# A change to a kernel

A Trainium2 kernel in raw Bass. Each change is traced through the code before it is run; then its result is given, and at the end why.

## The inputs

From the reference program:

~~~python
D_MODEL = 1024
BATCH = 1
SEQ = 512
DEPTH = 1
HEAD_DIM = 64
D_ATTN = D_MODEL // 2
D_RWKV = D_MODEL - D_ATTN
N_Q_HEADS = D_ATTN // HEAD_DIM
N_KV_HEADS = max(1, N_Q_HEADS // 4)
Q_PER_KV = N_Q_HEADS // N_KV_HEADS
D_KV = N_KV_HEADS * HEAD_DIM
WINDOW = 128
BLOCK = 128
N_BUCKETS = 32
MAX_DISTANCE = 128
N_RWKV_HEADS = D_RWKV // HEAD_DIM
LORA_DECAY = 64
LORA_ICLR = 64
LORA_GATE = 128
RWKV_COLS = 3 * D_RWKV + LORA_DECAY + LORA_ICLR + LORA_GATE
RWKV_SPLITS = (D_RWKV, 2 * D_RWKV, 3 * D_RWKV, 3 * D_RWKV + LORA_DECAY, 3 * D_RWKV + LORA_DECAY + LORA_ICLR)
D_IN = D_ATTN + 2 * D_KV + RWKV_COLS
D_FF = 4 * D_MODEL
CONV_WIDTH = 3
NORM_EPS = 1e-6
GN_EPS = 64e-5
NEG_INF = -1e30
DEPTH_2 = 2
ROT_DIM = HEAD_DIM // 4
ROPE_THETA = 500000.0
Q_BLOCK = 128
EPS = 1e-6
FOX_HEADS = D_MODEL // (2 * HEAD_DIM)
FOX_WIDTH = FOX_HEADS * HEAD_DIM
FOX_FGATE_BIAS = 3.0
DIFF_V_DIM = 2 * HEAD_DIM
DIFF_HEADS = D_MODEL // (2 * DIFF_V_DIM)
DSA_NOPE = HEAD_DIM - ROT_DIM
def setup_inputs(seed=0):
    out = dict(first_inputs(seed))
    for name, value in second_inputs(seed + 1).items():
        if name != "x":
            out[name + "_2"] = value
    return out
def setup_inputs(seed=0):
    import zlib
    import numpy as np
    out = dict(_drawn_inputs(seed))
    spreads = {}
    factors = {'norm_mix_post': 2.691,
     'norm_ffn_pre': 2.943,
     'norm_ffn_post': 3.988,
     'sinks': 4.297,
     'ln_x_g': 3.039,
     'attn_norm_2': 3.798,
     'ffn_norm_2': 4.288,
     'final_norm_2': 2.848,
     'ev_fgate_b_2': 5.496,
     'ev_lambda_q1_2': 3.653,
     'ev_lambda_k1_2': 2.684,
     'ev_subln_2': 7.25,
     'od_kv_norm_2': 8.0,
     'ffn_conv_b_2': 4.213}
    for name, (base, spread) in spreads.items():
        noise = np.random.default_rng([zlib.crc32(name.encode()), seed]).standard_normal(out[name].shape)
        drawn = base * np.exp(spread * noise) if base else spread * noise
        out[name] = __import__('jax').numpy.asarray(drawn.astype(out[name].dtype))
    for name, factor in factors.items():
        out[name] = (out[name] * factor).astype(out[name].dtype)
    return out
~~~

## The kernel

This version passes the check below. Parts that the changes do not touch are left out, as marked.

~~~python
from contextlib import ExitStack, contextmanager
import math
import numpy as np
import concourse.bass as bass
from concourse import mybir
ALU = mybir.AluOpType
ACT = mybir.ActivationFunctionType
AX = mybir.AxisListType
F32 = mybir.dt.float32
F32R = mybir.dt.float32r
P = 128
D = 1024
KD = D // P
S = 512
NT = S // P
HD = 64
NH = 8
# ... lines 18 to 85 left out
class Signal:
    def __init__(self, handle):
        self.h, self.n = handle, 0
    def by(self, ins):
        ins.then_inc(self.h, 1)
        self.n += 1
        return ins
class Chain:
    def __init__(self, eng, signal, turn=None):
        self.eng, self.s, self.turn = eng, signal, turn
    def __call__(self, ins):
        self.s.by(ins)
        self.eng.wait_ge(self.s.h, self.s.n if self.turn is None else self.turn + self.s.n)
# ... lines 99 to 102 left out
def _program(nc, a, out, whole):
    names = [0]
    def sb(ctx, name, shape, dt=F32, side=None):
        names[0] += 1
        tile = ctx.enter_context(nc.sbuf_tensor(f"{name}_{names[0]}", shape, dt, side=side))
        rest = -(-4 * math.prod(shape[1:]) // 32) * 32 % 128
        if rest:
            names[0] += 1
            ctx.enter_context(nc.sbuf_tensor(f"pad_{names[0]}", [P, (128 - rest) // 4], F32, side=side))
        return tile
    here, stale, clear = [], [], []
    def sig(name, kept=False):
        names[0] += 1
        h = clear.pop() if clear and not kept else whole.enter_context(nc.semaphore(f"{name}_{names[0]}"))
        if not kept:
            here.append(h)
        return Signal(h)
    @contextmanager
    def stage(params=None):
# ... lines 122 to 125 left out
            def _(pool):
                for h in old:
                    pool.sem_clear(h)
                if params:
                    params(pool)
# ... lines 131 to 134 left out
    bank = [banks[:, i, :] for i in range(8)]
    scratch = nc.dram_tensor("scratch", (NH, RLEN), F32, kind="Internal").ap()
    forgets = nc.dram_tensor("forgets", (NH, S), F32, kind="Internal").ap()
    whole.enter_context(nc.sbuf_tensor("first_pad", [P, 24], F32))
    xT = sb(whole, "xT", [P, KD, S])
    cst = sb(whole, "cst", [P, 3 * P])
    ident, ones, pair = (cst[:, i * P:(i + 1) * P] for i in range(3))
# ... lines 142 to 147 left out
    def open_feed():
        feed["scope"] = ExitStack()
        feed["hi"], feed["lo"] = (sb(feed["scope"], n, [P, KD, S], F32R, "right") for n in ("xhi", "xlo"))
        feed["acc"], feed["rs"] = (sb(feed["scope"], n, [P, S], F32, "right")[:, :] for n in ("acc", "rs"))
# ... lines 152 to 171 left out
    RAW, CUT, AHEAD = 2, 4, 2
    LOADED = RAW + AHEAD
# ... lines 174 to 177 left out
    w_hi, w_lo, w_used = (sig(n, True) for n in ("w_hi", "w_lo", "w_used"))
    def rows(w, r0, nr, c0, nc_=P):
        return w[r0:r0 + nr * P, bass.ds(c0, nc_)].rearrange("(k p) n -> p k n", p=P)
    def tile_of(w, c0, r0=0, nr=KD):
        return lambda slot: [(slot[:, 0:nr, :], rows(w, r0, nr, c0))]
# ... lines 183 to 187 left out
    wd, wod = a["od_w_in_2"][0], a["od_w_out_2"][0]
# ... lines 189 to 193 left out
    in_ev = [tile_of(we, c0) for c0 in [1544, 2056] + [2568 + 128 * m for m in range(4)] + [o + 128 * m for m in range(1, 4) for o in (1544, 2056)]
             + [1536] + [1024 + 128 * m for m in range(4)] + [o + 128 * m for m in range(4) for o in (0, 512)]]
    in_od = [tile_of(wd, 656 + 128 * m) for m in range(2)] + [twice(wd, 916), tile_of(wd, 912)] \
        + [tile_of(wd, 128 * m) for m in range(4)] + [twice(wd, 640), tile_of(wd, 512)] \
        + [tile_of(wd, 980 + 128 * m) for m in range(12)]
    def up_slots(w, ff, first, pairs):
        return [tile_of(w, o + 128 * (first + m)) for m in range(pairs) for o in (0, ff)]
    def down_slots(w, first, parts):
        return [tile_of(w, 128 * m, 128 * (first + k), n) for m in range(KD) for k, n in parts]
    PARTS1 = [(0, 8), (8, 8)]
    PARTS2 = [(0, 6), (6, 6), (12, 5), (17, 5)]
    plan = list(in1) + [tile_of(wo1, 128 * m) for m in range(8)]
    for ch in range(2):
        plan += up_slots(wu1, FF1, 16 * ch, 16) + down_slots(wd1, 16 * ch, PARTS1)
# ... lines 208 to 214 stand in the diff
        if s >= len(plan):
            return
        if s >= RAW:
            sp.wait_ge(w_lo.h, s - RAW + 1)
        for dst, src in plan[s](raw[s % RAW]):
            sp.dma_start(dst, src).then_inc(loaded[s % RAW].h, 16)
# ... lines 221 to 224 left out
    height = [plan[s_](raw[s_ % RAW])[0][0].shape[1] for s_ in range(len(plan))]
    def split_hi(act, s):
        if s >= len(plan):
            return
        act.wait_ge(loaded[s % RAW].h, arrived[s])
        if s >= CUT:
            act.wait_ge(w_used.h, s - CUT + 1)
        n = height[s]
        w_hi.by(act.activation(whi[s % CUT][:, 0:n, :], raw[s % RAW][:, 0:n, :], ACT.Copy))
    def lower(pool, b, c, n):
        return pool.tensor_tensor(wlo[c][:, 0:n, :], raw[b][:, 0:n, :], whi[c][:, 0:n, :].bitcast(F32), ALU.subtract)
    def split_lo(pool, s):
        if s >= len(plan):
            return
        pool.wait_ge(w_hi.h, s + 1)
        w_lo.by(lower(pool, s % RAW, s % CUT, height[s]))
    def three_passes(pe, acc, b, n, hi, lo, first, last, ready=None):
        for k in range(n):
            if ready:
                pe.wait_ge(ready.h, k + 1)
            pe.matmul(acc, whi[b][:, k, :], hi(k), start=first and k == 0, stop=False)
            pe.matmul(acc, whi[b][:, k, :], lo(k), start=False, stop=False)
            mm = pe.matmul(acc, wlo[b][:, k, :], hi(k), start=False, stop=last and k == n - 1)
        return mm
    act_chain, dve_chain = sig("act_chain", True), sig("dve_chain", True)
    def cst_dma(sp, dst, name, signal, rows_=P):
# ... lines 251 to 286 left out
    def setup():
        with ExitStack() as ctx:
            xin = sb(ctx, "xin", [P, NT, D])
            prow = sb(ctx, "prow", [P, P])
            sq = sb(ctx, "sq", [P, 2, S])
            hi, lo, acc = feed["hi"], feed["lo"], feed["acc"]
            s_x, s_p, turned, taken, packed = sig("s_x"), sig("s_p", True), sig("turned"), sig("taken"), sig("packed")
            squared, summed, uppered = sig("squared"), sig("summed"), sig("uppered")
# ... lines 295 to 301 left out
            def _(sp):
                sp.dma_start(cst[:, :], a["cst"][:, 0:3 * P]).then_inc(s_x.h, 16)
                sp.dma_start(xin[:, :, :], a["x"][0].rearrange("(t p) d -> p t d", p=P)).then_inc(s_x.h, 16)
                for s in range(LOADED):
                    load(sp, s)
            @block.tensor
            def _(pe):
                pe.wait_ge(s_p.h, 16 * len(rows_of))
                pe.wait_ge(s_x.h, 32)
                pe.transpose(bank[7][:, 0:NROW], prow[0:NROW, :], ident[0:NROW, 0:NROW]).then_inc(packed.h, 1)
                for k in range(KD):
# ... lines 313 to 316 left out
                    mm.then_inc(turned.h, 1)
            @block.vector
            def _(dve):
                dve.wait_ge(packed.h, 1)
                dve.tensor_copy(pcol[:, :], bank[7][:, 0:NROW]).then_inc(taken.h, 1)
                for k in range(KD + 1):
                    if k < KD:
                        dve.wait_ge(turned.h, k + 1)
                        dve.tensor_copy(xT[:, k, :], bank[k][:, :]).then_inc(taken.h, 1)
                    if k >= 1:
                        dve.wait_ge(taken.h, k + 1)
                        dve.wait_ge(uppered.h, k)
                        dve.scalar_tensor_tensor(lo[:, k - 1, :], xT[:, k - 1, :], col("norm_mix_pre", k - 1), hi[:, k - 1, :].bitcast(F32),
                                                 ALU.mult, ALU.subtract)
                    if k >= 2:
                        dve.wait_ge(squared.h, k)
                        if k >= 3:
                            dve.wait_ge(summed.h, k - 2)
                        dve.tensor_tensor(acc, acc, sq[:, (k - 1) % 2, :], ALU.add).then_inc(summed.h, 1)
            @block.scalar
            def _(act):
                for k in range(KD):
                    act.wait_ge(taken.h, k + 2)
                    act.activation(hi[:, k, :], xT[:, k, :], ACT.Identity, scale=col("norm_mix_pre", k)).then_inc(uppered.h, 1)
                    if k >= 3:
                        act.wait_ge(summed.h, k - 2)
                    act.activation(sq[:, k % 2, :] if k else acc, xT[:, k, :], ACT.Square).then_inc(squared.h, 1)
                for s in range(AHEAD):
                    split_hi(act, s)
    class Rstd:
# ... lines 347 to 351 left out
        def sums(self, pe, q, tile):
            for t in range(NT):
                x = t * self.n + q
                mm = pe.matmul(bank[self.base][:, x:x + 1], tile[:, t * P:(t + 1) * P], ones[:, 0:1], start=True, stop=True)
            return mm
# ... lines 357 to 367 left out
        def dve(self, dve):
            dve.wait_ge(self.ready.h, 1)
# ... lines 370 to 375 left out
    def norm(src, n, width, eps, finish, groups=1):
        with ExitStack() as ctx:
            sq = sb(ctx, "sq", [P, n, S])
            squared, added = sig("squared"), sig("added")
# ... lines 380 to 383 left out
            def _(act):
                for k in range(n):
                    squared.by(act.activation(sq[:, k, :], src(k), ACT.Square))
                rs.act(act)
            @block.tensor
            def _(pe):
                for q in range(groups):
                    if per > 1:
                        pe.wait_ge(added.h, (q + 1) * (per - 1))
                    else:
                        pe.wait_ge(squared.h, q + 1)
                    mm = rs.sums(pe, q, sq[:, q * per, :])
                rs.ready.by(mm)
                rs.pe(pe)
# ... lines 398 to 502 left out
        def __init__(self, ctx, cosT, sinT, banks_=(4, 5, 6)):
# ... lines 504 to 538 left out
    def project(n, dst, lead=None, side=None, post=None, before=None):
        s0 = state["s"]
# ... lines 541 to 546 left out
        with ExitStack() as ctx:
            def pool_part(pool):
# ... lines 549 to 560 left out
            def _(sp):
                side.sp(sp)
                for m in range(n):
                    load(sp, s0 + LOADED + m)
# ... lines 565 to 618 left out
    def project_out(oT, scale, mixed=None, make_side=None, nk=KD, halves=None):
        s0, n = state["s"], KD
        free, moved, uppered, squared, summed = (sig(x) for x in ("free", "moved", "uppered", "squared", "summed"))
        with ExitStack() as ctx:
            hi, lo = halves or (sb(ctx, "hi", [P, nk, S], F32R), sb(ctx, "lo", [P, nk, S], F32R))
            sq, acc = sb(ctx, "sq", [P, 2, S]), feed["acc"]
            lead = None if halves else Cut(oT, hi, lo, nk)
            side = make_side(ctx) if make_side else None
            def pool_part(pool):
                for m in range(n):
                    split_lo(pool, s0 + m + AHEAD)
            block = ctx.enter_context(stage(pool_part))
            @block.sync
            def _(sp):
                if side:
                    side.sp(sp)
                for m in range(n):
                    load(sp, s0 + LOADED + m)
# ... lines 637 to 687 left out
    def ffn(w_up, ff, w_down, conv, first, pairs, parts, func, add, acc_to, make_lead=None, tail=None):
# ... lines 689 to 901 left out
        def __init__(self, ctx, rows_, turned, widest, turned_width=None):
# ... lines 903 to 907 left out
        def __init__(self, ctx, units, s_banks, t_banks, o_banks, sink=None, lam=None, buffers=4, share=None):
# ... lines 909 to 977 left out
                    ins = dve.tensor_tensor_reduce(self.ex[u % self.NE][:, g, 0:w], bank[banks_[g]][:, 0:w], x["bias"][g], -HD ** -0.5,
                                                    3e38 if self.sink is None else x["nsink"][g], ALU.add, ALU.min, self.f(u, "neg", g))
# ... lines 980 to 1040 left out
            def _(pe):
                for i in range(at.U + 4):
                    at.pe(pe, i)
            @block.vector
            def _(dve):
                for i in range(at.U + 5):
                    at.dve(dve, i)
            @block.scalar
            def _(act):
                for i in range(at.U + 4):
                    at.act(act, i)
# ... lines 1052 to 1056 left out
            def _(pe):
                for n, (_, srcs) in enumerate(pairs):
                    if n >= 8:
                        pe.wait_ge(taken.h, n - 7)
                    for q, src in enumerate(srcs):
                        mm = pe.transpose(bank[n % 8][:, q * P:(q + 1) * P], src, ident)
                    mm.then_inc(flipped.h, 1)
            @block.vector
            def _(dve):
                for n, (dst, srcs) in enumerate(pairs):
                    dve.wait_ge(flipped.h, n + 1)
                    dve.tensor_copy(dst, bank[n % 8][:, 0:len(srcs) * P].rearrange("p (q c) -> p q c", q=len(srcs))).then_inc(taken.h, 1)
# ... lines 1069 to 1326 left out
                def _(sp):
                    sp.dma_start(wgu, a["w_gate_up"][0]).then_inc(got.h, 16)
# ... lines 1329 to 1349 left out
                def _(act):
                    for m in range(4):
                        act.wait_ge(gd.h, m + 1)
                        act.activation(sqd[:, m, :], dd[:, m, :], ACT.Square).then_inc(g1.h, 1)
                    act.wait_ge(g3.h, 1)
                    act.activation(st[:, 1, :], st[:, 0, :], ACT.Sqrt).then_inc(rooted.h, 1)
# ... lines 1356 to 1410 left out
        N, s0 = len(in1), state["s"]
# ... lines 1412 to 1425 left out
        tanhed, lifted, gates, scanned, squared, summed, bounded, rooted, inverted, spread, normed, bonus_in, bonus_sum, bonus, exped = (
            sig(x) for x in ("tanhed", "lifted", "gates", "scanned", "squared", "summed", "bounded", "rooted", "inverted", "spread",
                             "normed", "bonus_in", "bonus_sum", "bonus", "exped"))
        lead = Ready(ctx)
        block = ctx.enter_context(stage())
# ... lines 1431 to 1624 left out
    def even_mixer(oT, f):
        lam_init = 0.8 - 0.6 * math.exp(-0.3 * 0)
        N, OUT, s0 = len(in_ev), KD, state["s"]
        ROT, BV, AF, AV = [0, 1, 6, 7, 8, 9, 10, 11], 2, 12, 13
        DIFF, FOX, VB_TURN, VA_TURN, NORM = 8, 20, 7, 18, 18
        with ExitStack() as ctx:
            vta, vtb = (sb(ctx, n, [P, NT, 4, P]) for n in ("vta", "vtb"))
            ident_r, mask_r = (sb(ctx, n, [P, P], F32R)[:, :] for n in ("ident_r", "mask_r"))
# ... lines 1633 to 1640 left out
            hi2, lo2, hi1, lo1 = (sb(ctx, n, [P, 4, S], F32R) for n in ("hi2", "lo2", "hi1", "lo1"))
            of_a = [vta[:, t, :, :].rearrange("p m n -> p (m n)") for t in range(NT)]
            of_b = [vtb[:, t, :, :].rearrange("p m n -> p (m n)") for t in range(NT)]
            rt, crs, srs, sq = of_a[0:2], of_a[2], of_a[3], of_b
# ... lines 1645 to 1650 left out
            for h in range(4):
                for n in range(NT):
                    x = (n + 1) * P
                    first_units.append(dict(maps=[(bq[p0:p0 + HD, h, n * P:x], bk[p0:p0 + HD, h, 0:x]) for p0 in (0, HD)], w=x, mask=None,
                                            bias=[mask[:, S - x:S]] * 2, values=[[vtb[:, b, h, :]] for b in range(n + 1)], dst=ob[:, h, n * P:x]))
# ... lines 1656 to 1661 left out
            free, got, summed, exped, made, did, spreading, stored, vb_turned, vb_taken, va_turned, va_taken = (
                sig(n) for n in ("free", "got", "summed", "exped", "made", "did", "spreading", "stored", "vb_turned", "vb_taken", "va_turned", "va_taken"))
            copied, swapped, used, turned, squared, totalled, meaned, rooted, inverted, spread, finished, uppered, ready, added, risen = (
# ... lines 1665 to 1674 left out
            def pool_part(pool):
# ... lines 1676 to 1704 left out
            def _(pe):
# ... lines 1706 to 1741 left out
                def turn(t, src, b, signal):
                    for q in range(4):
                        mm = pe.transpose(bank[b][:, q * P:(q + 1) * P], src[:, q, t * P:(t + 1) * P], ident)
                    mm.then_inc(signal.h, 1)
# ... lines 1746 to 1874 left out
            def _(dve):
# ... lines 1876 to 1900 left out
                def lower2(k):
                    dve.wait_ge(risen.h, k + 1)
                    dve.tensor_tensor(lo2[:, k, :], oT[:, k, :], hi2[:, k, :].bitcast(F32), ALU.subtract)
# ... lines 1904 to 1910 left out
                for m in range(N):
# ... lines 1912 to 1942 left out
                    if m in (FOX + 1, FOX + 2):
                        for k in (2 * (m - FOX - 1), 2 * (m - FOX - 1) + 1):
                            dve.wait_ge(uppered.h, k + 1)
                            dve.tensor_tensor(lo1[:, k, :], ob[:, k, :], hi1[:, k, :].bitcast(F32), ALU.subtract).then_inc(ready.h, 1)
                for i in range(2 * (N - FOX), LAST):
# ... lines 1948 to 1951 left out
                    if 1 <= j <= OUT:
                        dve.wait_ge(w_used.h, s0 + N + j)
                        dve.tensor_tensor(xT[:, j - 1, :], bank_of(N + j - 1), xT[:, j - 1, :], ALU.add).then_inc(added.h, 1)
# ... lines 1955 to 1973 left out
    class Indexer(Side):
# ... lines 1975 to 1980 left out
            self.score, self.work = (sb(ctx, n, [P, NT - 1, S]) for n in ("score", "work"))
            self.part = sb(ctx, "part", [P, 3, S])
            self.top, self.cnt = sb(ctx, "top", [P, NT - 1, 8]), sb(ctx, "cnt", [P, NT - 1])
            self.iwt = sb(ctx, "iwt", [P, NT, 4])
            self.sq = sb(ctx, "sq", [P, S])
# ... lines 1986 to 1995 left out
        def first_pe(self, pe):
            for t in range(NT):
                mm = pe.transpose(bank[7][:, t * P:(t + 1) * P], self.ciw[:, t * P:(t + 1) * P], ident)
            mm.then_inc(self.turned.h, 1)
            for x, (n, h) in enumerate(self.order):
                if x >= 3:
                    pe.wait_ge(self.clipped.h, x - 2)
                p0 = h % 2 * HD
                pe.matmul(bank[4 + x % 3][:, 0:(n + 1) * P], self.iq[p0:p0 + HD, h // 2, n * P:(n + 1) * P], self.ik[p0:p0 + HD, 0:(n + 1) * P],
                          start=True, stop=True).then_inc(self.logit.h, 1)
        def first_act(self, act):
            for x, (n, h) in enumerate(self.order):
                act.wait_ge(self.logit.h, x + 1)
                if x >= 3:
                    act.wait_ge(self.added.h, x - 2)
                act.activation(self.part[:, x % 3, 0:(n + 1) * P], bank[4 + x % 3][:, 0:(n + 1) * P], ACT.Relu).then_inc(self.clipped.h, 1)
        def pe(self, pe, free, m):
# ... lines 2013 to 2017 left out
            if m == self.ckv_at + 2:
                pe.wait_ge(self.squared.h, 1)
                pe.matmul(bank[7][:, :], ones, self.sq[:, :], start=True, stop=True).then_inc(self.summed.h, 1)
        def act(self, act, m):
            if m == self.ckv_at + 2:
                act.wait_ge(self.scaled.h, self.ckv_at + 1)
                act.activation(self.sq[:, :], self.ckv, ACT.Square).then_inc(self.squared.h, 1)
            if m == 14:
                act.wait_ge(self.meaned.h, 1)
                act.activation(self.sq[:, :], self.part[:, 0, :], ACT.Sqrt).then_inc(self.rooted.h, 1)
        def dve(self, dve, chain, free):
            dve.memset(self.ukp[:, :, 0:ROT], 0.0)
            dve.wait_ge(self.turned.h, 1)
            chain(dve.tensor_scalar(self.iwt[:, :, :], bank[7][:, :].rearrange("p (t n) -> p t n", t=NT)[:, :, 0:4], 0.5, None, ALU.mult))
            tiles_ = [(n, slice(0, (n + 1) * P)) for n in range(1, NT)]
            for x, (n, h) in enumerate(self.order):
                w = (n + 1) * P
                sc, part = self.score[:, n - 1, 0:w], self.part[:, x % 3, 0:w]
# ... lines 2036 to 2038 left out
                else:
                    dve.wait_ge(self.added.h, x)
                    self.added.by(dve.scalar_tensor_tensor(sc, part, self.iwt[:, n, h:h + 1], sc, ALU.mult, ALU.add))
            dve.wait_ge(self.got.h, 80)
            dve.wait_ge(self.added.h, len(self.order))
            for n, _ in tiles_:
                x = self.score[:, n - 1, n * P:(n + 1) * P]
                ins = dve.tensor_tensor(x, x, self.future, ALU.add)
            chain(ins)
            rotations = {3: 0, 5: 1, 7: 2, 9: 3, 10: self.kr_at}
            for i in range(self.ROUNDS):
                for n, w in tiles_:
                    if i:
                        dve.wait_ge(self.struck.h, 3 * (i - 1) + n)
                    dve.max(self.top[:, n - 1, :], (self.work if i else self.score)[:, n - 1, w]).then_inc(self.found.h, 1)
# ... lines 2054 to 2059 left out
                if i == self.ROUNDS - 5:
                    dve.wait_ge(self.summed.h, 1)
                    dve.tensor_scalar(self.part[:, 0, :], bank[7][:, :], 1.0 / P, EPS, ALU.mult, ALU.add).then_inc(self.meaned.h, 1)
            dve.wait_ge(self.found.h, 3 * self.ROUNDS)
            def each(op):
                for n, w in tiles_:
                    ins = op(self.score[:, n - 1, w], self.work[:, n - 1, w], self.keep[:, n - 1, w], self.top[:, n - 1, 7:8],
                             self.cnt[:, n - 1:n])
                chain(ins)
# ... lines 2069 to 2071 left out
            each(lambda sc, wk, kp, thr, cnt: dve.tensor_scalar(sc, sc, thr, None, ALU.is_equal))
            each(lambda sc, wk, kp, thr, cnt: dve.tensor_tensor_scan(wk, sc, sc, 0.0, ALU.add, ALU.max))
            each(lambda sc, wk, kp, thr, cnt: dve.scalar_tensor_tensor(wk, wk, cnt, sc, ALU.is_le, ALU.mult))
            each(lambda sc, wk, kp, thr, cnt: dve.tensor_tensor(kp, kp, wk, ALU.add))
            each(lambda sc, wk, kp, thr, cnt: dve.tensor_scalar(kp, kp, -1.0, 1e30, ALU.add, ALU.mult))
            dve.wait_ge(self.rooted.h, 1)
            chain(dve.reciprocal(self.part[:, 1, :], self.sq[:, :]))
# ... lines 2079 to 2085 stand in the diff
                ckv, kr = sb(ds, "ckv", [P, 1, S]), sb(ds, "kr", [P, 1, S])
                ukp = sb(ds, "ukp", [P, NH, HD])
                wuv = sb(ds, "wuv", [P, NH, HD])
                future = sb(ds, "future", [P, P])
                keep = sb(ds, "keep", [P, NT - 1, S])
                with ExitStack() as pr:
                    iq, ik, ciw = sb(pr, "iq", [P, 2, S]), sb(pr, "ik", [P, S]), sb(pr, "ciw", [P, S])
                    with ExitStack() as c1:
# ... lines 2094 to 2096 left out
                    dsts = [cq[:, m, :] for m in range(4)] + [kr[:, 0, :], ckv[:, 0, :]] + [t[:, m, :] for t in (sq_, sk_, sv_) for m in range(4)]
# ... lines 2098 to 2102 left out
                with ExitStack() as c1:
# ... lines 2104 to 2106 left out
                    def _(pe):
                        for m in range(4):
                            pe.matmul(bank[m][:, :], ukp[:, 2 * m:2 * m + 2, :].rearrange("p h n -> p (h n)"), ckv[:, 0, :],
                                      start=True, stop=True).then_inc(made.h, 1)
                        for t in range(NT):
                            pe.matmul(bank[4 + t][:, :], ckv[:, 0, t * P:(t + 1) * P], wuv[:, :, :].rearrange("p h n -> p (h n)"),
                                      start=True, stop=True).then_inc(made.h, 1)
                    @block.vector
                    def _(dve):
                        for m in range(4):
                            dve.wait_ge(made.h, m + 1)
                            dve.tensor_copy(dk[:, m, :], bank[m][:, :]).then_inc(keyed.h, 1)
                        dve.wait_ge(keyed.h, 4)
                        for p0 in (0, HD):
                            dve.tensor_copy(dk[p0:p0 + ROT, :, :], kr[p0:p0 + ROT, 0:1, :].broadcast_to([ROT, 4, S]))
                    @block.scalar
                    def _(act):
                        for t in range(NT):
                            act.wait_ge(made.h, 4 + t + 1)
                            act.activation(dv[:, t, :, :].rearrange("p m n -> p (m n)"), bank[4 + t][:, :], ACT.Copy)
                units = []
                for m in range(NH // 2):
                    for n in range(NT):
                        w = (n + 1) * P
                        units.append(dict(maps=[(cq[p0:p0 + HD, m, n * P:w], dk[p0:p0 + HD, m, 0:w]) for p0 in (0, HD)], w=w, mask=None,
                                          bias=[future[:, :] if n == 0 else keep[:, n - 1, 0:w]] * 2,
# ... lines 2133 to 2238 stand in the diff
            turned, stored = sig("turned"), sig("stored")
            copied = [sig("copied_act"), sig("copied_dve")]
            rs_ = Rstd(ctx, 1, D, EPS, 7)
            block = ctx.enter_context(stage())
            @block.tensor
            def _(pe):
                rs_.ready.by(rs_.sums(pe, 0, feed["acc"]))
                for n in range(2 * NT):
# ... lines 2247 to 2249 left out
                    for m in range(4):
                        mm = pe.transpose(bank[n][:, m * P:(m + 1) * P], xT[:, 4 * q + m, t * P:(t + 1) * P], ident)
                    mm.then_inc(turned.h, 1)
            @block.scalar
            def _(act):
                rs_.act(act)
                act.wait_ge(rs_.inverted.h, 1)
                for n in range(0, 2 * NT, 2):
                    act.wait_ge(turned.h, n + 1)
                    act.activation(res[:, n // NT, n % NT, :], bank[n][:, :], ACT.Identity, scale=rs_.st[:, 2, n % NT:n % NT + 1]).then_inc(copied[0].h, 1)
            @block.vector
            def _(dve):
                rs_.dve(dve)
                dve.wait_ge(rs_.inverted.h, 1)
                for n in range(1, 2 * NT, 2):
                    dve.wait_ge(turned.h, n + 1)
                    dve.tensor_scalar(res[:, n // NT, n % NT, :], bank[n][:, :], rs_.st[:, 2, n % NT:n % NT + 1], None, ALU.mult)\
                       .then_inc(copied[1].h, 1)
            @block.sync
            def _(sp):
                for n in range(2 * NT):
                    q, t = n // NT, n % NT
                    sp.wait_ge(copied[n % 2].h, n // 2 + 1)
                    sp.dma_start(out[0][t * P:(t + 1) * P, q * 4 * P:(q + 1) * 4 * P], res[:, q, t, :]).then_inc(stored.h, 16)
                sp.wait_ge(stored.h, 16 * 2 * NT)
# ... lines 2275 to 2277 left out
    def layer_one():
        with ExitStack() as rw:
# ... lines 2280 to 2284 left out
            with ExitStack() as at:
                qT, kvv, bias = sb(at, "qT", [P, 4, S]), sb(at, "kvv", [P, 4, S]), sb(at, "bias", [P, NH, 2 * P])
# ... lines 2287 to 2293 left out
        open_feed()
        project_out(f, None, f, OutSide)
        return f
    def layers():
        f = layer_one()
        for ch in range(2):
            ffn(wu1, FF1, wd1, conv1, 16 * ch, 16, PARTS1, ACT.Gelu_apprx_tanh, ch == 1, f,
                (lambda ctx, y: Post(ctx, f, "norm_mix_post", ("norm_ffn_pre", 0), y[0:2])) if ch == 0 else None,
                ("sums",) if ch == 1 else None)
        for layer in range(2):
            with ExitStack() as at:
                oT = sb(at, "oT", [P, KD, S])
                if layer == 0:
# ... lines 2307 to 2314 stand in the diff
    final()
    close_feed()
_OUTS = [((1, S, D), "float32")]
def kernel(**inputs):
    import numpy as _np
    import concourse.bacc as _bacc
# ... lines 2321 to 2323 left out
    arrays, args = {}, {}
    inputs["cst"] = constants()
    for name, value in inputs.items():
        v = _np.ascontiguousarray(value)
        arrays[f"in_{name}_dram"] = v
        args[name] = nc.dram_tensor(f"in_{name}_dram", v.shape, _mybir.dt.from_np(v.dtype), kind="ExternalInput").ap()
# ... lines 2330 to 2333 left out
~~~

## The check

Each version is built for the chip and then run in the instruction-level simulator with its race detector on. The run must end, and the outputs must be finite and agree with the reference within bounds. A version can fail by a data race, a semaphore race, a deadlock, NaN or inf, wrong values, a read of memory that it has not written, or a refusal by the build. The simulator fills memory that was never written with NaN and refuses most reads of bytes that still belong to an earlier tile.

## Change 1, to the kernel above

~~~diff
--- before.py
+++ after.py
@@ -208,7 +208,7 @@
     for layer in range(2):
         plan += (in_ev, in_od)[layer]
         plan += ([tile_of(woe, 128 * m, 512, 4) for m in range(8)] + [tile_of(woe, 128 * m, 0, 4) for m in range(8)] if layer == 0
-                 else [tile_of(wod, 128 * m) for m in range(8)])
+                 else [tile_of(wod, 128 * m, 0, 4) for m in range(8)] + [tile_of(wod, 128 * m, 512, 4) for m in range(8)])
         plan += up_slots(wu2[layer], FF2, 0, 22) + down_slots(wd2[layer], 0, PARTS2)
     state = {"s": 0}
     def load(sp, s):
@@ -2079,7 +2079,10 @@
             chain(dve.scalar_tensor_tensor(self.ckv, self.ckv, col("kv_norm"), self.part[:, 1, :], ALU.mult, ALU.mult))
     def odd_mixer(cosT, sinT, oT):
         with ExitStack() as ctx:
-            sq_, sk_, sv_ = (sb(ctx, n, [P, 4, S]) for n in ("sq", "sk", "sv"))
+            with ExitStack() as shape:
+                sq_, sk_ = (sb(shape, n, [P, 4, S]) for n in ("sq", "sk"))
+            hi2, lo2 = (sb(ctx, n, [P, 4, S], F32R) for n in ("hi2", "lo2"))
+            sv_ = sb(ctx, "sv", [P, 4, S])
             past, after = sb(ctx, "past", [P, P]), sb(ctx, "after", [P, P])
             with ExitStack() as ds:
                 cq = sb(ds, "cq", [P, 4, S])
@@ -2133,106 +2136,236 @@
                                           values=[[dv[:, b, m, p0:p0 + HD] for p0 in (0, HD)] for b in range(n + 1)],
                                           dst=oT[:, m, n * P:w]))
                 attend(units)
-            stick_breaking(sq_, sk_, sv_, past, after, oT)
-    def stick_breaking(q, k, v, past, after, oT):
+            stick_breaking(sq_, sk_, sv_, past[:, :], after[:, :], oT, hi2, lo2)
+            open_feed()
+            project_out(None, ("ffn_norm", KD), nk=4, halves=(hi2, lo2))
+    def stick_breaking(q, k, v, past, after, oT, hi2, lo2):
+        PAIRS, OUT, s0 = NH // 2, KD, state["s"]
         W = [S - b * P for b in range(NT)]
-        at_b = [sum(W[:b]) for b in range(NT)]
+        CHUNKS = [[(0, 0)], [(1, 0), (3, 3 * P)], [(2, 0)]]
+        LEN = [sum(W[b] for b, _ in c) for c in CHUNKS]
+        FROM = [sum(LEN[:r]) for r in range(3)]
+        at_b = {b: FROM[r] + c0 for r, c in enumerate(CHUNKS) for b, c0 in c}
         ALL = sum(W)
+        PARTS = {0: (0, 1, 2), 1: (3,), 2: (4,), 3: (5,), 4: (6,), 5: (7,)}
+        SPLITS = {-1: (2, 3), 0: (4, 5), 1: (6,), 2: (7,), 3: (8,), 4: (9,), 5: ()}
+        STEPS = range(-1, PAIRS + 2)
         with ExitStack() as ctx:
             vt = sb(ctx, "vt", [P, NT, 4, P])
-            turn([(vt[:, t, :, :], [v[:, m, t * P:(t + 1) * P] for m in range(4)]) for t in range(NT)])
-            zs = [sb(ctx, f"zs{i}", [P, ALL]) for i in range(3)]
-            sp_ = [sb(ctx, f"sp{i}", [P, ALL]) for i in range(2)]
-            aw = [sb(ctx, f"aw{i}", [P, ALL]) for i in range(2)]
-            zed, logs, masked, summed, args_, exped, cut, weighed, otk = (
-                sig(n) for n in ("zed", "logs", "masked", "summed", "args", "exped", "cut", "weighed", "otk"))
-            zcopied = sig("zcopied")
-            block = ctx.enter_context(stage())
+            zs = [sb(ctx, f"zs{i}", [P, 2, ALL]) for i in range(4)]
+            sp_ = [sb(ctx, f"sp{i}", [P, 2, ALL]) for i in range(2)]
+            two, three = sb(ctx, "two", [P, 2, 2 * P]), sb(ctx, "three", [P, 2, 3 * P])
+            hi1, lo1 = sb(ctx, "hi1", [P, 4, S], F32R), sb(ctx, "lo1", [P, 4, S], F32R)
+            ident_r, mask_r = (sb(ctx, n, [P, P], F32R)[:, :] for n in ("ident_r", "mask_r"))
+            (zed, zcopied, folded, absed, logs, softened, tails, summed, subbed, exped, weighed, otk, turned, vt_taken, masking, uppered, ready, added, risen) = (
+                sig(n) for n in ("zed", "zcopied", "folded", "absed", "logs", "softened", "tails", "summed", "subbed", "exped", "weighed", "otk",
+                                 "turned", "vt_taken", "masking", "uppered", "ready", "added", "risen"))
+            def pool_part(pool):
+                def tail(u, g):
+                    s = sp_[u % 2]
+                    pool.wait_ge(softened.h, 2 * u + g + 1)
+                    if u >= 1:
+                        pool.wait_ge(summed.h, 6 * (u - 1) + 3 * g + 3)
+                    pool.tensor_copy(two[:, g, 0:P], s[:, g, at_b[2]:at_b[2] + P]).then_inc(tails.h, 1)
+                    pool.tensor_tensor(two[:, g, P:2 * P], s[:, g, at_b[2] + P:at_b[2] + 2 * P], s[:, g, at_b[3]:at_b[3] + P], ALU.add).then_inc(tails.h, 1)
+                    pool.tensor_copy(three[:, g, 0:P], s[:, g, at_b[1]:at_b[1] + P]).then_inc(tails.h, 1)
+                    pool.wait_ge(tails.h, 8 * u + 4 * g + 2)
+                    pool.tensor_tensor(three[:, g, P:3 * P], s[:, g, at_b[1] + P:at_b[1] + 3 * P], two[:, g, :], ALU.add).then_inc(tails.h, 1)
+                for i in STEPS:
+                    if 0 <= i < PAIRS:
+                        tail(i, 0)
+                        tail(i, 1)
+                    for j in SPLITS[i]:
+                        split_lo(pool, s0 + j)
+            block = ctx.enter_context(stage(pool_part))
+            @block.sync
+            def _(sp):
+                for j in range(OUT):
+                    load(sp, s0 + LOADED + j)
             @block.tensor
             def _(pe):
-                for i in range(NH + 2):
-                    if i < NH:
-                        p0 = i % 2 * HD
-                        for b in range(NT):
-                            if i >= 1:
-                                pe.wait_ge(zcopied.h, (i - 1) * NT + b + 1)
-                            pe.matmul(bank[b][:, 0:W[b]], k[p0:p0 + HD, i // 2, b * P:(b + 1) * P], q[p0:p0 + HD, i // 2, b * P:S],
-                                      start=True, stop=True).then_inc(zed.h, 1)
-                    u = i - 1
-                    if 0 <= u < NH:
-                        pe.wait_ge(masked.h, u + 1)
-                        for b in range(NT):
-                            x = u * NT + b
-                            if x >= 3:
-                                pe.wait_ge(args_.h, x - 2)
-                            o = bank[4 + x % 3]
-                            mm = pe.matmul(o[:, 0:W[b]], after[:, :], sp_[u % 2][:, at_b[b]:at_b[b] + W[b]], start=True, stop=b == NT - 1)
-                            for c in range(b + 1, NT):
-                                mm = pe.matmul(o[:, (c - b) * P:W[b]], ones, sp_[u % 2][:, at_b[c]:at_b[c] + W[c]], start=False, stop=c == NT - 1)
+                def score(m, r):
+                    n = 3 * m + r
+                    if n >= 2:
+                        pe.wait_ge(zcopied.h, 2 * (n - 1))
+                    base = 2 * (n % 2)
+                    for b, c0 in CHUNKS[r]:
+                        for x0 in range((W[b] - 1) // (2 * P) * 2 * P, -1, -2 * P):
+                            x1 = min(x0 + 2 * P, W[b])
+                            for g, p0 in enumerate((0, HD)):
+                                pe.matmul(bank[base + g][:, c0 + x0:c0 + x1], k[p0:p0 + HD, m, b * P:(b + 1) * P],
+                                          q[p0:p0 + HD, m, b * P + x0:b * P + x1], start=True, stop=False, skip_group_check=True)
+                        for g in range(2):
+                            mm = pe.matmul(bank[base + g][:, c0:c0 + P], ident_r, mask_r, start=False, stop=True, skip_group_check=True)
+                    mm.then_inc(zed.h, 1)
+                def sums(u):
+                    s = sp_[u % 2]
+                    for g in range(2):
+                        pe.wait_ge(softened.h, 2 * u + g + 1)
+                        for r in range(3):
+                            n = 6 * u + 3 * g + r
+                            if n >= 2:
+                                pe.wait_ge(subbed.h, n - 1)
+                            o = bank[4 + n % 2]
+                            for b, c0 in CHUNKS[r]:
+                                past_it = {0: three[:, g, :], 1: two[:, g, :], 2: s[:, g, at_b[3]:at_b[3] + P]}
+                                mm = pe.matmul(o[:, c0:c0 + W[b]], after, s[:, g, at_b[b]:at_b[b] + W[b]], start=True, stop=b == NT - 1,
+                                               skip_group_check=True)
+                                if b < NT - 1:
+                                    pe.wait_ge(tails.h, 8 * u + 4 * g + 4)
+                                    mm = pe.matmul(o[:, c0 + P:c0 + W[b]], ones, past_it[b], start=False, stop=True, skip_group_check=True)
                             mm.then_inc(summed.h, 1)
-                    u = i - 2
-                    if 0 <= u < NH:
-                        p0 = u % 2 * HD
-                        pe.wait_ge(cut.h, u + 1)
-                        if u >= 1:
-                            pe.wait_ge(otk.h, u)
-                        for b in range(NT):
-                            mm = pe.matmul(bank[7][p0:p0 + HD, b * P:S], vt[:, b, u // 2, p0:p0 + HD], aw[u % 2][:, at_b[b]:at_b[b] + W[b]],
-                                           start=b == 0, stop=b == NT - 1)
-                        mm.then_inc(weighed.h, 1)
+                def weigh(u):
+                    if u >= 1:
+                        pe.wait_ge(otk.h, u)
+                    pe.wait_ge(vt_taken.h, NT)
+                    pe.wait_ge(exped.h, 2 * u + 2)
+                    for b in range(NT):
+                        for g, p0 in enumerate((0, HD)):
+                            mm = pe.matmul(bank[6][p0:p0 + HD, b * P:S], vt[:, b, u, p0:p0 + HD], zs[u % 4][:, g, at_b[b]:at_b[b] + W[b]],
+                                           start=b == 0, stop=b == NT - 1, skip_group_check=True)
+                    mm.then_inc(weighed.h, 1)
+                def part(j):
+                    pe.wait_ge(w_lo.h, s0 + j + 1)
+                    pe.wait_ge(ready.h, 4)
+                    if j:
+                        pe.wait_ge(added.h, j)
+                    three_passes(pe, bank[7][:, :], (s0 + j) % CUT, 4, lambda x: hi1[:, x, :], lambda x: lo1[:, x, :], True, True).then_inc(w_used.h, 1)
+                pe.wait_ge(masking.h, 2)
+                for i in STEPS:
+                    parts = list(PARTS.get(i, ()))
+                    if i + 1 < PAIRS:
+                        score(i + 1, 0)
+                        score(i + 1, 1)
+                    if i == -1:
+                        score(0, 2)
+                        for t in range(NT):
+                            if t >= 2:
+                                pe.wait_ge(vt_taken.h, t - 1)
+                            for m in range(4):
+                                mm = pe.transpose(bank[4 + t % 2][:, m * P:(m + 1) * P], v[:, m, t * P:(t + 1) * P], ident)
+                            mm.then_inc(turned.h, 1)
+                    if i == 0:
+                        part(parts.pop(0))
+                        part(parts.pop(0))
+                    if 0 <= i - 1 < PAIRS:
+                        if i == 1:
+                            pe.wait_ge(vt_taken.h, NT)
+                        sums(i - 1)
+                    if 0 < i + 1 < PAIRS:
+                        score(i + 1, 2)
+                    if i == PAIRS + 1:
+                        part(parts.pop(0))
+                    if 0 <= i - 2 < PAIRS:
+                        weigh(i - 2)
+                    for j in parts:
+                        part(j)
             @block.scalar
             def _(act):
-                chain = Chain(act, act_chain)
                 act.preload_act_table_set("natural_log_exp_and_others")
-                for i in range(NH + 2):
-                    if i < NH:
-                        if i >= 3:
-                            act.wait_ge(args_.h, (i - 2) * NT)
-                        if i >= 2:
-                            act.wait_ge(summed.h, (i - 1) * NT)
-                        for b in range(NT):
-                            act.wait_ge(zed.h, i * NT + b + 1)
-                            zcopied.by(act.activation(zs[i % 3][:, at_b[b]:at_b[b] + W[b]], bank[b][:, 0:W[b]], ACT.Copy, scale=HD ** -0.5))
-                        act.wait_ge(zcopied.h, (i + 1) * NT)
-                        s = sp_[i % 2][:, :]
-                        chain(act.activation(s, zs[i % 3][:, :], ACT.Abs))
-                        chain(act.activation(s, s, ACT.Exp, scale=-1.0))
-                        logs.by(act.activation(s, s, ACT.Ln, bias=1.0))
-                    u = i - 1
-                    if 0 <= u < NH:
-                        act.wait_ge(args_.h, (u + 1) * NT)
-                        exped.by(act.activation(aw[u % 2][:, :], aw[u % 2][:, :], ACT.Exp))
+                act.activation(ident_r, ident, ACT.Copy).then_inc(masking.h, 1)
+                def copy(m, r):
+                    n = 3 * m + r
+                    act.wait_ge(zed.h, n + 1)
+                    if m >= 4:
+                        act.wait_ge(weighed.h, m - 3)
+                    for g in range(2):
+                        act.activation(zs[m % 4][:, g, FROM[r]:FROM[r] + LEN[r]], bank[2 * (n % 2) + g][:, 0:LEN[r]], ACT.Copy, scale=HD ** -0.5)\
+                            .then_inc(zcopied.h, 1)
+                def soften(u, g):
+                    s = sp_[u % 2][:, g, :]
+                    act.wait_ge((folded, absed)[g].h, u + 1)
+                    act.activation(s, s, ACT.Exp, scale=(1.0, -1.0)[g]).then_inc(logs.h, 1)
+                    act.wait_ge(logs.h, 4 * u + 2 * g + 1)
+                    act.activation(s, s, ACT.Ln, bias=1.0).then_inc(logs.h, 1)
+                def absolute(m):
+                    act.wait_ge(zcopied.h, 6 * m + 6)
+                    if m >= 2:
+                        act.wait_ge(summed.h, 6 * (m - 2) + 6)
+                    act.activation(sp_[m % 2][:, 1, :], zs[m % 4][:, 1, :], ACT.Abs).then_inc(absed.h, 1)
+                def weights(u, g):
+                    act.wait_ge(subbed.h, 6 * u + 3 * g + 3)
+                    act.activation(zs[u % 4][:, g, :], zs[u % 4][:, g, :], ACT.Exp).then_inc(exped.h, 1)
+                for i in STEPS:
+                    if 0 <= i < PAIRS:
+                        soften(i, 0)
+                        soften(i, 1)
+                    if i + 1 < PAIRS:
+                        copy(i + 1, 0)
+                        copy(i + 1, 1)
+                    if 0 <= i - 1 < PAIRS:
+                        weights(i - 1, 0)
+                    if i + 1 < PAIRS:
+                        copy(i + 1, 2)
+                    if i + 1 < PAIRS:
+                        absolute(i + 1)
+                    if 0 <= i - 1 < PAIRS:
+                        weights(i - 1, 1)
+                    if i == -1:
+                        for x in range(4):
+                            act.activation(hi1[:, x, :], oT[:, x, :], ACT.Copy).then_inc(uppered.h, 1)
                     u = i - 2
-                    if 0 <= u < NH:
-                        p0 = u % 2 * HD
+                    if 0 <= u < PAIRS:
                         act.wait_ge(weighed.h, u + 1)
-                        otk.by(act.activation(oT[p0:p0 + HD, 4 + u // 2, :], bank[7][p0:p0 + HD, :], ACT.Copy))
+                        act.activation(oT[:, 4 + u, :], bank[6][:, :], ACT.Copy).then_inc(otk.h, 1)
+                        act.wait_ge(otk.h, u + 1)
+                        act.activation(hi2[:, u, :], oT[:, 4 + u, :], ACT.Copy).then_inc(risen.h, 1)
+                    for j in SPLITS[i]:
+                        split_hi(act, s0 + j)
             @block.vector
             def _(dve):
-                chain = Chain(dve, dve_chain)
-                for i in range(NH + 1):
-                    u = i - 1
-                    if 0 <= u < NH:
-                        w = aw[u % 2]
-                        if u >= 2:
-                            dve.wait_ge(weighed.h, u - 1)
-                        for b in range(NT):
-                            dve.wait_ge(summed.h, u * NT + b + 1)
-                            x = slice(at_b[b], at_b[b] + W[b])
-                            chain(dve.tensor_tensor(w[:, x], zs[u % 3][:, x], bank[4 + (u * NT + b) % 3][:, 0:W[b]], ALU.subtract))
-                            args_.by(dve.tensor_scalar(w[:, x], w[:, x], 0.0, None, ALU.min))
-                    if i < NH:
-                        s = sp_[i % 2]
-                        dve.wait_ge(logs.h, i + 1)
-                        chain(dve.scalar_tensor_tensor(s[:, :], zs[i % 3][:, :], 0.0, s[:, :], ALU.max, ALU.add))
-                        for b in range(NT):
-                            ins = dve.tensor_tensor(s[:, at_b[b]:at_b[b] + P], s[:, at_b[b]:at_b[b] + P], past[:, :], ALU.mult)
-                        masked.by(ins)
-                    if 0 <= u < NH:
-                        dve.wait_ge(exped.h, u + 1)
-                        for b in range(NT):
-                            ins = dve.tensor_tensor(w[:, at_b[b]:at_b[b] + P], w[:, at_b[b]:at_b[b] + P], past[:, :], ALU.mult)
-                        cut.by(ins)
+                dve.tensor_scalar(mask_r, past, 1e30, -1e30, ALU.mult, ALU.add).then_inc(masking.h, 1)
+                def fold(m):
+                    dve.wait_ge(zcopied.h, 6 * m + 5)
+                    if m >= 2:
+                        dve.wait_ge(summed.h, 6 * (m - 2) + 3)
+                    z = zs[m % 4][:, 0, :]
+                    dve.scalar_tensor_tensor(sp_[m % 2][:, 0, :], z, -1.0, z, ALU.mult, ALU.min).then_inc(folded.h, 1)
+                def soften(u, g):
+                    s = sp_[u % 2][:, g, :]
+                    dve.wait_ge(logs.h, 4 * u + 2 * g + 2)
+                    dve.scalar_tensor_tensor(s, zs[u % 4][:, g, :], 0.0, s, ALU.max, ALU.add).then_inc(softened.h, 1)
+                def subtract(u, g):
+                    for r in range(3):
+                        n = 6 * u + 3 * g + r
+                        dve.wait_ge(summed.h, n + 1)
+                        if n == 6 * u + 3 * g:
+                            dve.wait_ge(softened.h, 2 * u + g + 1)
+                        x = zs[u % 4][:, g, FROM[r]:FROM[r] + LEN[r]]
+                        dve.tensor_tensor(x, x, bank[4 + n % 2][:, 0:LEN[r]], ALU.subtract).then_inc(subbed.h, 1)
+                def add(j):
+                    dve.wait_ge(w_used.h, s0 + j + 1)
+                    dve.tensor_tensor(xT[:, j, :], bank[7][:, :], xT[:, j, :], ALU.add).then_inc(added.h, 1)
+                def lower2(u):
+                    dve.wait_ge(risen.h, u + 1)
+                    dve.tensor_tensor(lo2[:, u, :], oT[:, 4 + u, :], hi2[:, u, :].bitcast(F32), ALU.subtract)
+                for i in STEPS:
+                    parts = list(PARTS.get(i, ()))
+                    if i == -1:
+                        fold(0)
+                        for t in range(NT):
+                            dve.wait_ge(turned.h, t + 1)
+                            dve.tensor_copy(vt[:, t, :, :].rearrange("p m n -> p (m n)"), bank[4 + t % 2][:, :]).then_inc(vt_taken.h, 1)
+                        for x in range(4):
+                            dve.wait_ge(uppered.h, x + 1)
+                            dve.tensor_tensor(lo1[:, x, :], oT[:, x, :], hi1[:, x, :].bitcast(F32), ALU.subtract).then_inc(ready.h, 1)
+                        continue
+                    if i == 0:
+                        add(parts.pop(0))
+                        add(parts.pop(0))
+                    for g in range(2):
+                        if 0 <= i - 1 < PAIRS:
+                            subtract(i - 1, g)
+                        if i < PAIRS:
+                            soften(i, g)
+                    if i + 1 < PAIRS:
+                        fold(i + 1)
+                    if 0 <= i - 3 < PAIRS:
+                        lower2(i - 3)
+                    for j in parts:
+                        add(j)
+                lower2(PAIRS - 1)
+            state["s"] += OUT
     def final():
         with ExitStack() as ctx:
             res = sb(ctx, "res", [P, 2, NT, 4 * P])
@@ -2307,8 +2440,6 @@
                     even_mixer(oT, f)
                 else:
                     odd_mixer(cosT, sinT, oT)
-                    open_feed()
-                    project_out(oT, ("ffn_norm", KD))
             ffn(wu2[layer], FF2, wd2[layer], conv2[layer], 0, 22, PARTS2, ACT.Silu, True, xT, lambda ctx, y: Ready(ctx),
                 ("feed", "attn_norm", KD) if layer == 0 else ("last", "final_norm"))
     layers()
~~~

### Trace

1. Hunks in order.
- Plan: layer 1's output projection becomes 8 slots of rows 0-511, then 8 slots of rows 512-1023, each 4 high.
- `odd_mixer`: `sq_`, `sk_` are allocated in a scope that closes at once. `hi2`, `lo2` (F32R) follow, then `sv_`.
- Tail of `odd_mixer`: `open_feed()` and `project_out(None, ..., nk=4, halves=(hi2, lo2))` move inside.
- `stick_breaking` is rewritten around 4 head pairs: `zs` x4, `sp_` x2, `two`, `three`, `hi1`/`lo1`, `ident_r`/`mask_r`. Banks 0-3 hold scores, 4-5 transposes and sums, 6 the weighted values, 7 the projection. There are 18 semaphores plus Pool and SP work.
- `layers()` loses its two calls.

2. Do the weight rows match the data? `hi1` comes from `oT[:, 0:4]`, rows 0-511, using slots s0..s0+7. `hi2` comes from `oT[:, 4+u]`, rows 512-1023, using the next eight. `state["s"] += OUT` runs before `project_out` reads the state. The pairing is right.

3. Aliasing. All four tiles are [128,4,512] at 4 bytes, 8192 B per partition with no pad, so stack allocation puts `hi2` on `sq_` and `lo2` on `sk_`. Is `q` overwritten early? `hi2[:, u]` is written after `weighed >= u+1`, and every `score(u, r)` precedes `weigh(u)` on PE. The PSUM page of the Trainium skill says matmuls start and complete in program order. `lo2[:, u]` waits `risen >= u+1`, which comes later still. Slice u covers only `q[:, u]`, so `score(3, ...)` reading slice 3 at step 2 is untouched by the write of slice 0. Nothing printed writes `hi2` or `lo2` before then.

4. Space. ALL = 1280. In bytes: hi2/lo2 16384, sv 8192, past/after 1024, vt 8192, zs 40960, sp_ 20480, two 2048, three 3072, hi1/lo1 16384, ident_r/mask_r 1024; together 117760. xT 16384, oT 16384, cst 1536, first_pad 96 and weight rings of 40960 (2+4+4 tiles of 4096) bring 193120. Against about 212992 this leaves 19872. The sizes and lifetimes of `f`, `cosT` and `pcol` are in left-out lines, so the exact total cannot be formed.

5. Score banks. Chunk 0 issues x0 = 256, then 0. Chunk 1 issues b=1 at 256, 0 and its mask, then b=3 at columns 384-512 and its mask. `start=True` clears the whole bank's bits, so is the mask added? The last start before each mask matmul is x0 = 0, which sets the bits of c0..c0+P. The mask therefore accumulates, and cleared bits elsewhere leave the data alone. The two row tiles g=0,1 use banks base and base+1, never one bank.

6. Masked arithmetic. `mask_r` is 0 or -1e30, and after the scale it is -1.25e29. `fold` gives -|z|, exp gives 0, ln(1+0)=0 and max(z,0)=0, so softplus is 0. After the subtraction, exp gives 0. Nothing becomes inf or NaN, so the removed `past` multiplications are covered. The removed min with 0 matters only by rounding, since the `after` sum includes the element itself.

7. Layout and tails. `at_b` = {0:0, 1:512, 3:896, 2:1024}. `two` = b2 block 0, then b2 block 1 + b3. `three` = b1 block 0, then b1 blocks 1-2 + `two`. Widths 3P, 2P and P match `o[:, c0+P:c0+W[b]]`. In chunk 1, b=3's start comes after b=1's ones pass, so nothing is lost. Pool waits `tails >= 8u+4g+2` before reading `two`. Each core reads only its own partitions, and the wait covers completion.

8. Counts for the scores. n=2 waits `zcopied >= 2`, n=5 waits 8, n=11 waits 20; each frees the banks of n-2. `fold(m)` waits 6m+5, the g=0 copy of r=2. `absolute(m)` waits 6m+6. ACT exp/ln reach `logs` 4u+2g+1 and +2, matching both waits.

9. Reuse of `sp_`, `two`, `three`. `fold(2)` waits `summed >= 3`; `absolute(2)` waits 6. `sums` waits for all four tails of its half before r=0's ones pass, so Pool's reads are finished too. Pool at u=1 waits `summed` 3 and 6 before rewriting. `zs` has four buffers for four pairs and is never reused.

10. Banks 4-7. Transposes wait `vt_taken >= t-1`; sums start after `vt_taken >= 4`, and n>=2 waits `subbed >= n-1`. Bank 6 waits `otk >= u`. Its two halves lie in different quadrants, so both b=0 starts are safe. Bank 7 waits `added >= j`.

11. Weight pipeline. On entry, loads reach s0+3 and splits s0+1. Splits j=4,5 at step 0 need parts 0,1 (PE step 0); j=6 needs part 2 (step 0), j=7 part 3 (step 1), j=8 part 4 (step 2), j=9 part 5 (step 3). Parts 4..7 need splits from steps 0, 0, 1, 2. Loads s0+4..s0+11 wait for `w_lo` from splits j=2..9. Eight of each keeps the pipeline offset.

12. Deadlock by hand. Step -1: PE scores 0-2, ACT copies, DVE folds and then takes the transposes. Step 0: PE parts 0 and 1 meet DVE `add(0)`, `add(1)`, first in its step; `score(1,2)` then feeds ACT `copy(1,2)`. Step 1: could `sums(0)` half 1 starve on DVE's `soften(1,0)`? That needs ACT `soften(1,0)`, first in ACT's step, whose `folded >= 2` came in step 0. It advances. Step 2: `weigh(0)` needs `exped >= 2` from ACT step 1. Step 5: part 7, `weigh(3)`, ACT `risen` 4, DVE `lower2(2)`, `add(7)`, `lower2(3)`. No cycle appears.

13. Operands. Pool touches only SBUF. F32R matmuls pair F32R with F32R, written by ACT or DVE as F32R. DVE's two-input SBUF ops all start at partition 0. `masking >= 2` is the total of both increments, so no partial set satisfies it.

14. Weighing. No ordering, count or value fault follows from the printed lines. The riskiest access is `hi2`/`lo2` over `sq_`/`sk_`, closed by `act.wait_ge(weighed.h, u + 1)` and `dve.wait_ge(risen.h, u + 1)`. The residual risks are the unseen space total and the builder's view of a released handle. The forecast is a pass.

Verdict before the run: it passes the check (chance of passing: 77 in 100).

### Result

The version passed the check.

## Why change 1 passed

A near version deadlocked:

~~~text
DeadlockException: Deadlock detected!
simulate(): machine quiescent with 71 timeline(s) still parked — deadlock:
  core 0 I-13138: parked on SemWait { wait: SyncWait { sync_type: semaphore, id: 103, ant_name: Some("w_lo_25"), wait_mode: sem_ge_imm, wait_value: Some(267), wait_reg: None }, receive_overhead_ns: 0 }
  core 0 I-13181: parked on SemWait { wait: SyncWait { sync_type: semaphore, id: 165, ant_name: Some("copied_343"), wait_mode: sem_ge_imm, wait_value: Some(1), wait_reg: None }, receive_overhead_ns: 29 }
  core 0 I-13548: parked on SemWait { wait: SyncWait { sync_type: semaphore, id: 161, ant_name: Some("vb_turned_339"), wait_m
~~~

From that version to this one:

~~~diff
--- before.py
+++ after.py
@@ -2239,4 +2239,5 @@
                         score(i + 1, 1)
                     if i == -1:
+                        score(0, 2)
                         for t in range(NT):
                             if t >= 2:
@@ -2252,5 +2253,5 @@
                             pe.wait_ge(vt_taken.h, NT)
                         sums(i - 1)
-                    if i + 1 < PAIRS:
+                    if 0 < i + 1 < PAIRS:
                         score(i + 1, 2)
                     if i == PAIRS + 1:
~~~

The place most easily broken is the entry step, i == -1, where PE and DVE wait on each other. On DVE, `fold(0)` comes first and waits `zcopied >= 5`. Chunks 0 and 1 give only four copies; the fifth comes from chunk 2. Only after that does DVE take transposes.

PE issues transposes 0 and 1 into banks 4 and 5, but transpose 2 waits `vt_taken >= 1`, which DVE raises behind `fold(0)`. In this version `score(0, 2)` precedes the transpose loop. Its own wait, `zcopied >= 2`, is met by ACT's chunk 0 copies, so the fold runs and frees the transposes.

In the near version `score(0, 2)` stood after the loop. PE waited for `vt_taken`, DVE for the fifth `zcopied`, and ACT for the third `zed`. The rule is in the code: each queue issues in order, and this cycle has no exit.

The message fits but does not name that pair under this stage's semaphore names. The `w_lo_25` wait for 267 is likely the sync engine's load, starved downstream. `copied_343` and `vb_turned_339` are likely recycled handles, since `sig` does `clear.pop()` and the old name stays.

The guard `0 < i + 1 < PAIRS` keeps chunk 2 of pair 0 from being issued twice.

On a chip. No chip run of this version is shown, and a pass in the simulator leaves that open.

The trace in hindsight. The forecast was right. Step 12 decided it: "PE scores 0-2, ACT copies, DVE folds and then takes the transposes" is the true order. It did not state that `fold(0)` needs the fifth copy while transpose 2 needs `vt_taken >= 1`, so the narrowest place closed without its numbers.

Step 1 is false in "There are 18 semaphores": the tuple names 19, from `zed` to `risen`. Step 13 is false in "written by ACT or DVE as F32R": `wlo`, an operand of the same matmuls, is written by Pool in `lower`.

Step 4 rested on left-out sizes, as it said. The pass settles that space doubt and step 14's doubt about a released handle, for this build and simulator.

To carry over. When one engine's queue holds both the producer of a value and a ring of transposes drained by that value's consumer, list both queues for the first step with wait values, and, where the consumer waits for that value ahead of its first drain, check that the producer is issued before the first transpose that waits for a drain.
